# A change to a kernel

A Trainium2 kernel in raw Bass. Each change is traced through the code before it is run; then its result is given, and at the end why.

## The inputs

From the reference program:

~~~python
D_MODEL = 1024
BATCH = 1
SEQ = 256
DEPTH = 1
DEC_BATCH = 8
DEC_SEQ = 8
PAST_LEN = 256
PAGE_SIZE = 128
PLE_DIM = 256
BRANCH_WIDTH = D_MODEL
A_WIDTH = BRANCH_WIDTH
A_GROUPS = 4
A_GROUP_WIDTH = A_WIDTH // A_GROUPS
CHUNK = 128
N_HEADS = 16
HEAD_DIM = BRANCH_WIDTH // N_HEADS
N_KV_HEADS = 4
HEADS_PER_KV = N_HEADS // N_KV_HEADS
CMP_LEN = 32
CMP_STRIDE = 16
CMP_HIDDEN = 256
SEL_LEN = 64
SEL_TOP = 16
SEL_QBLOCK = 64
WINDOW = 512
WIN_QBLOCK = 128
N_BUCKETS = 32
MAX_DISTANCE = 128
N_GROUPS = 4
EXPERTS_PER_GROUP = 8
N_EXPERTS = N_GROUPS * EXPERTS_PER_GROUP
TOP_K = 2
D_EXPERT = 512
MOE_BLOCK = 128
N_KV_SLOTS = 6
N_CACHE_SLOTS = 4
KV_COLS = N_KV_SLOTS * N_KV_HEADS * HEAD_DIM
NSA_GATE_COLS = 3 * N_HEADS
MERGE_GATE_COLS = 2 * D_MODEL
SPLIT_POINTS = (A_WIDTH, 2 * A_WIDTH, 2 * A_WIDTH + BRANCH_WIDTH,
                2 * A_WIDTH + BRANCH_WIDTH + KV_COLS,
                2 * A_WIDTH + BRANCH_WIDTH + KV_COLS + NSA_GATE_COLS)
EPS = 1e-6
NEG = -1e30
~~~

The reference program's inputs, by name, type and shape:

~~~text
x_prompt: float32 [1, 256, 1024]
x_sample: float32 [8, 8, 1024]
cache_kv: float32 [1, 21, 128, 4, 4, 64]
state_win_kv: float32 [1, 8, 256, 2, 4, 64]
page_table: int32 [8, 2]
p_prompt: float32 [1, 1, 256, 256]
p_sample: float32 [1, 8, 8, 256]
rel_bias: float32 [32, 16]
norm_mix: float32 [1, 1024]
w_in: float32 [1, 1024, 6704]
v_norm: float32 [1, 1024]
w_spatial: float32 [1, 4, 128, 128]
b_spatial: float32 [1, 4, 128]
pe_cmp: float32 [1, 2, 32, 64]
w_phi1: float32 [1, 2, 2048, 256]
w_phi2: float32 [1, 2, 256, 64]
w_branch: float32 [1, 2, 1024, 1024]
w_out: float32 [1, 1024, 1024]
norm_ffn: float32 [1, 1024]
w_router_group: float32 [1, 1024, 4]
b_router_group: float32 [1, 4]
w_router_expert: float32 [1, 1024, 32]
b_router_expert: float32 [1, 32]
w_exp_gate: float32 [1, 32, 1024, 512]
w_exp_up: float32 [1, 32, 1024, 512]
w_exp_down: float32 [1, 32, 512, 1024]
norm_ple: float32 [1, 1024]
w_ple_gate: float32 [1, 1024, 1024]
w_ple_proj: float32 [1, 256, 1024]
final_norm: float32 [1024]
~~~

## The kernel

This version passes the check below. Parts that the changes do not touch are left out, as marked.

~~~python
from contextlib import ExitStack
import numpy as np
import concourse.bass as bass
from concourse import mybir
F32 = mybir.dt.float32
I32 = mybir.dt.int32
U32 = mybir.dt.uint32
ALU = mybir.AluOpType
ACT = mybir.ActivationFunctionType
AX = mybir.AxisListType
D = 1024
KT = D // 128
# ... lines 13 to 23 left out
NE, EPG, NG, DE = 32, 8, 4, 512
# ... lines 25 to 29 left out
TILES = ((0, 128), (128, 128), (256, 64))
# ... lines 31 to 63 left out
def psum_plan():
# ... lines 65 to 75 left out
    before, jobs = jobs, []
# ... lines 77 to 111 left out
    def assign(some, banks):
        for n, (name, releases) in enumerate(some):
            bank = banks[n % len(banks)]
# ... lines 115 to 136 left out
def build(nc, x_prompt, x_sample, cache_kv, state_win_kv, page_table, p_prompt, p_sample, rel_bias,
# ... lines 138 to 147 left out
    with ExitStack() as ctx:
        def sb(name, shape, dt=F32):
            return ctx.enter_context(nc.sbuf_tensor(name, shape, dt))
        def sem(name):
            return ctx.enter_context(nc.semaphore(name))
        def scratch(name, shape, dt=F32):
            return nc.dram_tensor(name, shape, dt, kind="Internal").ap()
        ps = ctx.enter_context(nc.psum_tensor("ps", [128, 8, 512], F32))
# ... lines 156 to 166 left out
        stat = sb("stat", [128, 5, 4, 3])
# ... lines 168 to 203 left out
        xn2 = reg_x[:, 0:3072].rearrange("p (t n) -> p t n", t=3)
# ... lines 205 to 207 left out
        ye = [reg_x[:, a:a + 512] for a in (7168, 4096)]
        xg = reg_x[:, 3072:3584]
# ... lines 210 to 242 left out
        p_in = reg_pc[:, 0:768].rearrange("p (t n) -> p t n", t=3)
# ... lines 244 to 265 left out
        bank_full = [sem(f"bank_full{i}") for i in range(8)]
        bank_read = [sem(f"bank_read{i}") for i in range(8)]
        chunk_in = [sem(f"chunk_in{i}") for i in range(9)]
        x_in, diag_ready = [sem(f"x_in{i}") for i in range(3)], sem("diag_ready")
        rs_ready, h_ready = sem("rs_ready"), sem("h_ready")
        ident_in, cst_sem, rows_in, table_in = sem("ident_in"), sem("cst_in"), sem("rows_in"), sem("table_in")
        rel_row, small_w = sem("rel_row"), sem("small_w")
        br_in, w2_in, pg_in = sem("br_in"), sem("w2_in"), [sem(f"pg_in{i}") for i in range(2)]
        selw_ready, sel_turned, selT_ready, combined = sem("selw_ready"), sem("sel_turned"), sem("selT_ready"), sem("combined")
        x_main, cb_shifted = sem("x_main"), sem("cb_shifted")
        hist_in = [sem(f"hist_in{i}") for i in range(NB)]
        keys_in = [sem(f"keys_in{i}") for i in range(2)]
        values_in = [sem(f"values_in{i}") for i in range(2)]
        tab_out, bias_in, mask_in, gate_out, gate_in = sem("tab_out"), sem("bias_in"), sem("mask_in"), sem("gate_out"), sem("gate_in")
        kv_out, out_done = sem("kv_out"), sem("out_done")
        stat_init, sq_done, var_ready, rms_ready, rstd_ready = sem("stat_init"), sem("sq_done"), sem("var_ready"), sem("rms_ready"), sem("rstd_ready")
        xn_dve, xn_act, normed = sem("xn_dve"), sem("xn_act"), sem("normed")
        pe_row, h1_pad, b1_ready = sem("pe_row"), sem("h1_pad"), sem("b1_ready")
        qs_zero, csub, cexp, pc_ready = sem("qs_zero"), sem("csub"), sem("cexp"), sem("pc_ready")
        pp_in, x1_done, kcp_ready, wr_ready = sem("pp_in"), sem("x1_done"), sem("kcp_ready"), sem("wr_ready")
        normalised = sem("normalised")
# ... lines 287 to 293 stand in the diff
            sem("sel_ready"), sem("gathered"), sem("xe_ready"), sem("up_done"), sem("silu_done"), sem("sg_ready"),
            sem("turned"), sem("he_ready"),
# ... lines 296 to 302 stand in the diff
        gain_e_in = sem("gain_e_in")
        blank, blanked, row_put, row_in = sem("blank"), sem("blanked"), sem("row_put"), sem("row_in")
        block = ctx.enter_context(nc.Block())
        def filled(eng, job):
            bank, full, _, _ = plan[job]
            eng.wait_ge(bank_full[bank], full)
            return ps[:, bank, :]
        def release(ins, job):
            ins.then_inc(bank_read[plan[job][0]], 1)
        def evacuated(eng, job):
            bank, _, _, read = plan[job]
            eng.wait_ge(bank_read[bank], read)
# ... lines 315 to 330 left out
        def _(sp):
# ... lines 332 to 434 left out
            with sp.If(most > SLOTS):
                sp.wait_ge(down_done, NE)
                with sp.Fori(0, NE) as e:
                    sp.wait_ge(ov["down"], e * EXTRA + 1)
# ... lines 439 to 442 left out
                sp.wait_ge(ov["down"], NE * EXTRA + 1)
        @block.tensor
        def _(pe):
            def begin(job):
                bank, _, read, _ = plan[job]
                if read:
                    pe.wait_ge(bank_read[bank], read)
# ... lines 450 to 466 left out
            def turned_tile(t):
                t0, rows = TILES[t]
                for half in range(2):
                    pe.wait_ge(x2_done, 2 * t + half + 1)
                    out = begin(("hT3", t, half))
                    for k in range(4):
                        c0 = 512 * half + 128 * k
# ... lines 474 to 693 left out
            def gm_parts(first, count):
                for n in range(first, first + count):
# ... lines 696 to 700 left out
                    c0 = 512 * k + 128 * (m % 4)
# ... lines 702 to 705 left out
            def u_parts(first, count):
                for n in range(first, first + count):
# ... lines 708 to 712 left out
                    c0 = 512 * k + 128 * m
# ... lines 714 to 722 left out
            for i in range(19):
# ... lines 724 to 730 left out
                first = 16 + 2 * i if i < 14 else 44 + 2 * (i - 16)
                if fill:
                    v_part(first)
                if 2 <= i <= 17:
                    j, pair, hh, qt, w_ = unit(i - 2)
                    pe.wait_ge(p_ready, i - 1)
                    for n in range(qt + 1):
                        out = begin(("pt", i - 2, n))
                        for part in range(4):
                            c0 = 512 * n + 128 * part
# ... lines 741 to 744 left out
                if i >= 3:
# ... lines 746 to 750 left out
                    for s in range(2):
                        for kt in range(n_kt):
                            for a in range(2):
                                g, c0 = 2 * pair + a, 128 * ((2 * a + s) * n_kt + kt)
# ... lines 755 to 874 left out
            def turned_half(t, half):
# ... lines 876 to 878 left out
                for k in range(4):
                    c0 = 512 * half + 128 * k
                    last = pe.transpose(out[:, rows * k:rows * k + rows], x[0:rows, t, c0:c0 + 128], ident[0:rows, 0:rows])
                finish(last, ("hT2", t, half))
            def routed(t, half):
                t0, rows = TILES[t]
# ... lines 885 to 887 left out
                out = ps[:, plan[("router", t)][0], :]
# ... lines 889 to 924 left out
            pe.wait_ge(p_in_s, 32)
            for k in range(2):
                turned_p = begin(("ppT", k))
                for t, (t0, rows) in enumerate(TILES):
                    last = pe.transpose(turned_p[:, t0:t0 + rows], p_in[0:rows, t, 128 * k:128 * k + 128], ident[0:rows, 0:rows])
                finish(last, ("ppT", k))
            pe.wait_ge(assigned, 2)
            pe.matmul(out[:, 32:64], upper, chosen[:, 1, :], start=False, stop=False)
# ... lines 933 to 942 stand in the diff
                for m in range(4):
                    last = pe.transpose(ps[:, bank, 128 * m:128 * m + 128], xg[:, 128 * m:128 * m + 128], ident)
                last.then_inc(s_done, 1)
            def turn_sel(i, bank):
                pe.wait_ge(selw_ready, i + 1)
                for t, (t0, rows) in enumerate(TILES):
                    last = pe.transpose(ps[:, bank, t0:t0 + rows], selw[0:rows, t, :], ident[0:rows, 0:rows])
# ... lines 950 to 966 left out
            def down(w_down, hb, out, rows=(0, 1, 2, 3), sg_count=None):
# ... lines 968 to 972 left out
                        last = pe.matmul(out[64 * c:64 * c + 64, :], hb[:, m, :], w[:, m, 512 * c:512 * c + 512],
                                         start=(m == 0), stop=(m == 3))
                return last
            rank_bank = plan["rank"][0]
# ... lines 977 to 987 stand in the diff
                w_gate, w_up = EXPERT_SLOTS[p % 3][0:2]
                first, last_one = keep == -1, keep == 3
                if keep is not None and keep >= 2:
                    pe.wait_ge(selT_ready, keep - 1)
                pe.wait_ge(xe_ready, e + 1)
# ... lines 993 to 1005 stand in the diff
                else:
                    down(slots[w_down], he[1 - par], ps[:, 5 - par, :], (2, 3), e + 1).then_inc(down_done, 1)
                turn_once(ps[:, 6, :]).then_inc(turned, 1)
                if keep in (0, 1, 2):
                    turn_sel(keep, 2 + par)
            def before_down(i, p):
                e, turn_no = i * 6 + p - 1, i * 2 + (p - 1) // 3 + 1
                pe.wait_ge(he_ready, e + 1)
                pe.wait_ge(ye_ready, e + 1)
                slot = EXPERT_SLOTS[(p - 1) % 3][2]
                pe.wait_ge(chunk_in[slot], (turn_no + uses[slot]) * 16)
# ... lines 1017 to 1026 left out
            combine(0, ye[1]).then_inc(combined, 1)
            before_down(NE // 6, NE % 6)
            down(slots[EXPERT_SLOTS[(NE - 1) % 3][2]], he[1], ps[:, 5, :]).then_inc(down_done, 1)
            pe.wait_ge(ye_ready, NE + 1)
            combine(1, ye[0]).then_inc(combined, 1)
            def last_stage():
                pe.wait_ge(ye_ready, NE + 2)
                combine(2, ye[1])
# ... lines 1035 to 1047 left out
            with pe.Else():
                pe.sem_inc(ov["down"], 1)
                pe.wait_ge(ye_ready, NE + 2)
                with pe.Fori(0, NE) as e:
                    for blk in range(EXTRA):
# ... lines 1053 to 1058 stand in the diff
                            pe.wait_ge(ov["chunk1"], (e + 1) * 16)
                            pe.wait_ge(ov["chunk2"], (e + 1) * 16)
                        pe.wait_ge(ov["xe"], n)
                        gate_up(slots[1], slots[2], xe[0], ps[:, 4, :]).then_inc(ov["up"], 1)
                        pe.wait_ge(ov["sg"], n)
                        turn(ps[:, 6, :]).then_inc(ov["turned"], 1)
                        pe.wait_ge(ov["he"], n)
                        down(slots[7], he[0], ps[:, 5, :]).then_inc(ov["down"], 1)
                pe.wait_ge(ov["ye"], NE * EXTRA + 1)
                last_stage()
        @block.scalar
        def _(act):
            chain = [0]
            def link(ins):
                chain[0] += 1
                ins.then_inc(act_chain, 1)
                act.wait_ge(act_chain, chain[0])
# ... lines 1076 to 1080 left out
            def squares(n, src, junk, tile_ready=None):
                act.wait_ge(stat_init, 1)
                for t, (_, rows) in enumerate(TILES):
                    if tile_ready:
                        tile_ready(t)
                    act.activation(junk[0:rows, t, :], src[t][0:rows, :], ACT.Square,
                                   accum_out=stat[0:rows, n, 0, t:t + 1]).then_inc(sq_done, 1)
                act.wait_ge(var_ready, n + 1)
                act.activation(stat[:, n, 2, :], stat[:, n, 1, :], ACT.Sqrt).then_inc(rms_ready, 1)
            def load_sqrt(n):
                act.wait_ge(stat_init, 1)
                link(act.activation(stat[:, n, 2, :], stat[:, 4 if n == 0 else n, 0, :], ACT.Sqrt))
            load_sqrt(0)
            evacuated(act, "cols")
            for k in range(1, KT, 2):
                if k < 7:
                    t = k // 2
                    rows = TILES[t][1]
                    act.wait_ge(x_in[t], 16)
                    act.activation(xn[0:rows, t, :], x[0:rows, t, :], ACT.Square,
                                   accum_out=stat[0:rows, 0, 0, t:t + 1]).then_inc(sq_done, 1)
                src = filled(act, ("hT", k))
                release(act.activation(hT[:, k, :], src[:, 0:N], ACT.Copy, scale=cols[:, k:k + 1]), ("hT", k))
            act.wait_ge(var_ready, 1)
            act.activation(stat[:, 0, 2, :], stat[:, 0, 1, :], ACT.Sqrt).then_inc(rms_ready, 1)
            src = filled(act, ("kv", 0, 1))
            act.wait_ge(rs_ready, 1)
            release(act.activation(kvc[:, :, :, 1, :], src.rearrange("p (s g d) -> p s g d", s=2, g=G), ACT.Copy, scale=rtok[:, 1:2]), ("kv", 0, 1))
            for c in (1, 2):
                src = filled(act, ("kv", c, 1))
                release(act.activation(kvp[:, 1, c - 1, :], src, ACT.Copy, scale=stat[:, 0, 3, 1:2]), ("kv", c, 1))
# ... lines 1112 to 1145 left out
            def copy_v(n):
# ... lines 1147 to 1149 left out
                if t == 2:
                    for half in range(2):
                        c0 = 512 * c + 256 * half
# ... lines 1153 to 1215 left out
            for t, (_, rows) in enumerate(TILES):
# ... lines 1217 to 1227 left out
            def square_row_sums(t):
                rows = TILES[t][1]
                act.wait_ge(x1_done, 2 * (0, 2, 1)[t] + 2)
                act.activation(xn2[0:rows, t, :], x[0:rows, t, :], ACT.Square,
                               accum_out=stat[0:rows, 2, 0, t:t + 1]).then_inc(sq_done, 1)
            def copy_turned(t, half):
                t0, rows = TILES[t]
                src = filled(act, ("hT2", t, half))
                release(act.activation(hT[:, 4 * half:4 * half + 4, t0:t0 + rows],
                                       src[:, 0:4 * rows].rearrange("p (k n) -> p k n", k=4), ACT.Copy), ("hT2", t, half))
            def root(group, ts):
                act.wait_ge(var_ready, 3 + group)
                act.activation(stat[:, 2, 2, ts], stat[:, 2, 1, ts], ACT.Sqrt).then_inc(rms_ready, 1)
# ... lines 1241 to 1243 left out
            for c in range(2):
                src = filled(act, ("xo", c, 2))
                release(act.activation(xo_half[:, c, :], src[64:128, 0:256], ACT.Copy), ("xo", c, 2))
# ... lines 1247 to 1253 left out
            act.activation(xn2[:, 1, :].rearrange("p (c m q) -> p c m q", c=2, m=4), x[:, 1, :].rearrange("p (c q m) -> p c m q", c=2, m=4),
                           ACT.Copy, scale=stat[:, 2, 3, 1:2]).then_inc(xn_act, 1)
            for k in range(2):
                src = filled(act, ("ppT", k))
                release(act.activation(pT[:, k, :], src[:, 0:N], ACT.Copy), ("ppT", k))
# ... lines 1259 to 1263 left out
            act.activation(dl, dl, ACT.Exp).then_inc(dexp, 1)
            def activated(i, par, last_one=False):
                e = i * 2 + par
                act.wait_ge(up_done, e + 1)
# ... lines 1268 to 1274 stand in the diff
                    act.wait_ge(ye_out[par], i * 16)
# ... lines 1276 to 1282 stand in the diff
            activated(1, 0)
            result(0, 1, True)
            activated(1, 1)
            result(1, 0)
            with act.Fori(2, NE // 2 - 1) as i:
# ... lines 1288 to 1297 left out
            act.activation(ye[1], ps[:, 5, :], ACT.Copy).then_inc(ye_ready, 1)
            act.wait_ge(ranked, 1)
            most = act.value_load(route[:, :].bitcast(I32)[0:1, 1019:1020], min_val=0, max_val=N)
            with act.If(most > SLOTS):
                act.wait_ge(combined, 2)
                act.sem_inc(ov["ye"], 1)
                with act.Fori(0, NE) as e:
# ... lines 1305 to 1311 stand in the diff
                        act.wait_ge(ov["out"], n)
                        act.activation(ye[0], ps[:, 5, :], ACT.Copy).then_inc(ov["ye"], 1)
                act.wait_ge(ov["ye"], NE * EXTRA + 1)
            load_sqrt(3)
            act.wait_ge(up_done, NE)
            for t, (t0, rows) in enumerate(TILES):
                if t == 1:
                    src = filled(act, ("cb", 2))
                    release(act.activation(cb_half, src[64:128, :], ACT.Copy), ("cb", 2))
                    evacuated(act, ("cb", 2))
                    act.sem_inc(cb_shifted, 1)
                for c in range(2):
                    src = filled(act, ("pp", c, t))
                    release(act.activation(pp[0:rows, t, 512 * c:512 * c + 512], src[0:rows, :], ACT.Copy), ("pp", c, t))
                act.wait_ge(x2_done, 2 * t + 2)
                act.activation(xn2[0:rows, t, :], x[0:rows, t, :], ACT.Square,
                               accum_out=stat[0:rows, 3, 0, t:t + 1]).then_inc(sq_done, 1)
                src = filled(act, ("hT3", t, 1))
                for k in range(4):
                    ins = act.activation(hT[:, 4 + k, t0:t0 + rows], src[:, rows * k:rows * k + rows], ACT.Copy, scale=cols[:, 20 + k:21 + k])
                release(ins, ("hT3", t, 1))
            act.wait_ge(var_ready, 5)
            act.activation(stat[:, 3, 2, :], stat[:, 3, 1, :], ACT.Sqrt).then_inc(rms_ready, 1)
            act.wait_ge(rstd_ready, 6)
            for t in range(3):
                rows = TILES[t][1]
                rs = stat[0:rows, 3, 3, t:t + 1]
                for c in range(2):
                    src = filled(act, ("pg", c, t))
                    if t == 2:
                        for half in range(2):
                            c0 = 512 * c + 256 * half
                            release(act.activation(pgate[0:64, t, c0:c0 + 256], src[64 * half:64 * half + 64, 0:256], ACT.Sigmoid,
                                                   scale=stat[64 * half:64 * half + 64, 3, 3, 2:3]), ("pg", c, t))
# ... lines 1346 to 1348 left out
                act.activation(ysb[0:rows, t, :], x[0:rows, t, :], ACT.Square,
                               accum_out=stat[0:rows, 4, 0, t:t + 1]).then_inc(sq_done, 1)
                act.wait_ge(var_ready, 6 + t)
                act.activation(stat[:, 4, 2, t:t + 1], stat[:, 4, 1, t:t + 1], ACT.Sqrt).then_inc(rms_ready, 1)
        @block.vector
        def _(dve):
            chain = [0]
            def link(ins):
                chain[0] += 1
                ins.then_inc(dve_chain, 1)
                dve.wait_ge(dve_chain, chain[0])
            def rstd(n, squared=None, count=None, ts=slice(0, 3)):
                dve.wait_ge(sq_done, squared or 3 * (n + 1))
                dve.tensor_scalar(stat[:, n, 1, ts], stat[:, n, 0, ts], 1.0 / D, EPS, ALU.mult, ALU.add).then_inc(var_ready, 1)
                dve.wait_ge(rms_ready, count or n + 1)
                dve.reciprocal(stat[:, n, 3, ts], stat[:, n, 2, ts]).then_inc(rstd_ready, 1)
                dve.wait_ge(rstd_ready, count or n + 1)
            dve.memset(stat[:, :, 0, :], 1.0).then_inc(stat_init, 1)
# ... lines 1367 to 1375 left out
            for t, (_, rows) in enumerate(TILES):
                dve.tensor_scalar(diag[0:rows, t, :], ident[0:rows, :], stat[0:rows, 0, 3, t:t + 1], None, ALU.mult).then_inc(diag_ready, 1)
# ... lines 1378 to 1384 left out
            for c in range(3):
# ... lines 1386 to 1391 left out
                for half in range(2):
                    c0, part = 512 * c + 256 * half, slice(64 * half, 64 * half + 64)
# ... lines 1394 to 1423 left out
            for par in range(2):
                rows = slice(64 * par, 64 * par + 64)
                dve.tensor_copy(kcp[rows, :, par, 0:NC], kcT[rows, :, 0, :]).then_inc(kcp_ready, 1)
# ... lines 1427 to 1484 left out
            dve.tensor_tensor(bn, bn, bs[:, PAST:PAST + NQ].unsqueeze(1).broadcast_to([128, NB * NB, NQ]), ALU.add).then_inc(bsn_ready, 1)
# ... lines 1486 to 1536 left out
            for b in range(NB + 1):
# ... lines 1538 to 1550 left out
                if b < NB:
# ... lines 1552 to 1554 left out
                    release(dve.tensor_tensor(buf[:, :, 0:256].rearrange("p s (l t) -> p s l t", l=2),
                                              src.rearrange("p (s l t) -> p s l t", s=2, l=2), bias, ALU.add), ("ss", b))
                    src = filled(dve, ("sn", b))
                    release(dve.tensor_tensor(buf[:, :, 256:320], src[:, 0:128].rearrange("p (s t) -> p s t", s=2),
                                              bsn[:, b, :].unsqueeze(1).broadcast_to([128, 2, 64]), ALU.add), ("sn", b))
# ... lines 1560 to 1583 left out
            for t, (_, rows) in enumerate(TILES):
                dve.scalar_tensor_tensor(out=v[t][0:rows, :], in0=v[t][0:rows, :], scalar=stat[0:rows, 1, 3, t:t + 1],
                                         in1=gain_v[0:rows, :], op0=ALU.mult, op1=ALU.mult).then_inc(v_ready, 1)
            dve.wait_ge(bmix_ready, 2)
            for m in range(KT):
                src = filled(dve, ("mx", m))
                job = ("mx", m)
                ins = dve.tensor_tensor(mix_tmp, src[:, 0:N], bmix[:, m // 2, :], ALU.add)
                release(ins, job)
                bank, _, read, _ = plan[job]
                dve.wait_ge(bank_read[bank], read + 1)
# ... lines 1595 to 1601 left out
            for m in range(KT):
                src = filled(dve, ("br", 1, m))
                dve.wait_ge(gm_ready, 2)
                evacuated(dve, ("br", 0, m))
# ... lines 1606 to 1612 stand in the diff
            dve.wait_ge(br_in, 64)
            dve.tensor_tensor(wr[:, :, :], wr[:, :, :], cols[:, 8:16].unsqueeze(2).broadcast_to([128, KT, 40]), ALU.mult).then_inc(wr_ready, 1)
            def add_half(t, c):
                src = filled(dve, ("xo", c, t))
                if t < 2:
                    xs = x[:, t, 512 * c:512 * c + 512]
                    release(dve.tensor_tensor(xs, xs, src, ALU.add), ("xo", c, t))
# ... lines 1620 to 1623 left out
                release(dve.tensor_tensor(xs, xs, src[0:64, 0:256], ALU.add), ("xo", c, 2))
                evacuated(dve, ("xo", c, 2))
                xs = x[0:64, 2, 512 * c + 256:512 * c + 512]
                dve.tensor_tensor(xs, xs, xo_half[:, c, :], ALU.add).then_inc(x1_done, 1)
            def copy_turned(t, half):
                t0, rows = TILES[t]
# ... lines 1630 to 1642 left out
            rank_a = route[:, 920:1016].rearrange("p (e t) -> p e t", e=NE)
            rank12, w_more, dest_more = route[:, 108:114], route[:, 114:120], route[:, 120:126]
            mostf = route[:, 1018:1019]
            stored, w_main, we1, we = route[:, 0:6], route[:, 6:12], route[:, 12:15], route[:, 15:18]
# ... lines 1647 to 1650 left out
            def choose(tiles, ts):
                n = len(tiles)
                for t in tiles:
                    rows = TILES[t][1]
                    src = filled(dve, ("router", t))
                    release(dve.scalar_tensor_tensor(out=logits[0:rows, t, :], in0=src[0:rows, 0:40],
                                                     scalar=stat[0:rows, 2, 3, t:t + 1], in1=biasr[0:rows, :],
                                                     op0=ALU.mult, op1=ALU.add), ("router", t))
# ... lines 1659 to 1672 left out
                link(dve.tensor_reduce(se8[:, ts, :], prod[:, ts, :].rearrange("p t (g j) -> p t j g", g=4), AX.X, ALU.add))
# ... lines 1674 to 1678 left out
                link(dve.scalar_tensor_tensor(out=e12[:, :, ts], in0=gf[:, ts].unsqueeze(1).broadcast_to([128, 2, n]),
                                              scalar=float(EPG), in1=i12[:, :, ts], op0=ALU.mult, op1=ALU.add))
# ... lines 1681 to 1686 left out
                return dve.tensor_tensor(aa[:, ts, :], a12[:, 0, ts, :], a12[:, 1, ts, :], ALU.add)
            add_half(0, 0)
            add_half(0, 1)
            copy_turned(0, 0)
            add_half(2, 0)
# ... lines 1692 to 1702 stand in the diff
            add_half(1, 1)
            copy_turned(1, 1)
            rstd(2, 9, 4, slice(1, 2))
# ... lines 1706 to 1711 stand in the diff
                                         ALU.is_equal)
            def times_gain(out, bank=7):
                return dve.tensor_tensor(out.rearrange("p (c m) n -> p m c n", c=2),
# ... lines 1715 to 1720 stand in the diff
            release(dve.tensor_copy(ranks, src[:, 0:96].rearrange("p (t e) -> p t e", t=3)), "rank")
# ... lines 1722 to 1727 stand in the diff
                link(dve.tensor_tensor(tmp, a_, ranks, ALU.mult))
                link(dve.tensor_reduce(i1, tmp, AX.X, ALU.add))
                rk = rank12[:, 3 * k:3 * k + 3]
                link(dve.tensor_scalar(rk, i1, -1.0, None, ALU.add))
                link(dve.scalar_tensor_tensor(out=place[:, 3 * k:3 * k + 3], in0=rk, scalar=float(NE), in1=e_, op0=ALU.mult, op1=ALU.add))
            dve.tensor_copy(placei, place).then_inc(ranked, 1)
            dve.wait_ge(gexp, 1)
            link(dve.tensor_reduce(den, lg4, AX.X, ALU.add))
            link(dve.reciprocal(pg, den))
            dve.wait_ge(dexp, 1)
            link(dve.tensor_scalar(den, dl, 1.0, None, ALU.add))
# ... lines 1739 to 1741 left out
            for k, (e_, a_) in enumerate(((e1, a1), (e2, a2))):
                rk, wm, wk = rank12[:, 3 * k:3 * k + 3], w_more[:, 3 * k:3 * k + 3], (w1_, w2_)[k]
                link(dve.tensor_scalar(stored[:, 3 * k:3 * k + 3], e_, float(STORED), None, ALU.is_lt))
# ... lines 1745 to 1747 left out
                dve.tensor_tensor(w_main[:, 3 * k:3 * k + 3], wk, stored[:, 3 * k:3 * k + 3], ALU.mult)
                link(dve.tensor_scalar(i1, rk, -float(SLOTS), 0.0, ALU.add, ALU.max))
                link(dve.scalar_tensor_tensor(out=dest_more[:, 3 * k:3 * k + 3], in0=e_, scalar=float(MORE), in1=i1, op0=ALU.mult, op1=ALU.add))
            dve.tensor_copy(route[:, :].bitcast(U32)[:, 126:132], dest_more).then_inc(ranked, 1)
            dve.wait_ge(ranked, 3)
            def slot_rows():
                dve.wait_ge(row_in, 32)
                dve.tensor_scalar(slot_row[:, :].bitcast(U32), slot_row[:, :], cst[:, K_HALF:K_HALF + 1], None, ALU.add).then_inc(ranked, 1)
            def weigh_slots(n):
# ... lines 1757 to 1759 left out
                link(dve.tensor_tensor(we, we, we1, ALU.add))
                for t in range(3):
                    ins = dve.tensor_scalar(selw[:, t, :].rearrange("p (a n) -> p a n", a=2),
                                            iota[:, 0:SLOTS].unsqueeze(1).broadcast_to([128, 2, SLOTS]),
                                            rank_a[:, e, t:t + 1], we[:, t:t + 1], ALU.is_equal, ALU.mult)
                ins.then_inc(selw_ready, 1)
            def expert_steps(i, par, last_one=False, keep=None, first=False):
                e = i * 2 + par
                if keep is not None:
                    weigh_slots(keep)
                if not last_one and keep != 2:
                    dve.wait_ge(gathered, e + 1)
                    select(e + 2, sel[par], 0).then_inc(sel_ready, 1)
                dve.wait_ge(silu_done, e + 1)
                dve.wait_ge(up_done, e + 1)
# ... lines 1775 to 1780 stand in the diff
                dve.tensor_copy(he[par].rearrange("p m n -> p (m n)"), ps[:, 6, 0:256]).then_inc(he_ready, 1)
                if first:
                    slot_rows()
                if keep is not None:
                    dve.wait_ge(sel_turned, keep + 1)
                    dve.tensor_copy(selT[keep], ps[:, 2 + par, 0:N]).then_inc(selT_ready, 1)
            expert_steps(0, 0, first=True)
# ... lines 1788 to 1795 left out
            for t, (_, rows) in enumerate(TILES):
                dve.wait_ge(rows_back[t], 32)
                for k in range(2):
                    dve.scalar_tensor_tensor(out=x[0:rows, t, :], in0=gath[k][t][0:rows, :], scalar=w_main[0:rows, 3 * k + t:3 * k + t + 1],
                                             in1=x[0:rows, t, :], op0=ALU.mult, op1=ALU.add).then_inc(x_main, 1)
                    dve.wait_ge(x_main, 2 * t + k + 1)
            most = dve.value_load(route[:, :].bitcast(I32)[0:1, 1019:1020], min_val=0, max_val=N)
            with dve.If(most > SLOTS):
                dve.wait_ge(ye_ready, NE + 2)
                with dve.Fori(0, NE) as e:
# ... lines 1806 to 1811 stand in the diff
                        dve.tensor_tensor(sg.rearrange("p (m q) -> p m q", m=4), sg.rearrange("p (m q) -> p m q", m=4),
                                  ps[64:128, 4, :].rearrange("p (q m) -> p m q", m=4), ALU.mult).then_inc(ov["sg"], 1)
                        dve.wait_ge(ov["turned"], n)
                        dve.tensor_copy(he[0].rearrange("p m n -> p (m n)"), ps[:, 6, 0:256]).then_inc(ov["he"], 1)
                        dve.wait_ge(ov["down"], n + 1)
                dve.wait_ge(ov["rows"], 96)
                for t, (_, rows) in enumerate(TILES):
                    for k in range(2):
                        dve.scalar_tensor_tensor(out=x[0:rows, t, :], in0=gath[k][t][0:rows, :],
                                                 scalar=w_more[0:rows, 3 * k + t:3 * k + t + 1],
                                                 in1=x[0:rows, t, :], op0=ALU.mult, op1=ALU.add).then_inc(ov["added"], 1)
                        dve.wait_ge(ov["added"], 2 * t + k + 1)
            for t, (t0, rows) in enumerate(TILES):
                if t < 2:
                    for c in range(2):
                        xs = x[0:rows, t, 512 * c:512 * c + 512]
                        src = filled(dve, ("cb", t, c))
                        release(dve.tensor_tensor(xs, xs, src, ALU.add), ("cb", t, c))
                        evacuated(dve, ("cb", t, c))
                        dve.sem_inc(x2_done, 1)
                if t == 1:
                    xs = x[0:64, 2, 0:512]
                    src = filled(dve, ("cb", 2))
                    release(dve.tensor_tensor(xs, xs, src[0:64, :], ALU.add), ("cb", 2))
                    evacuated(dve, ("cb", 2))
                    dve.sem_inc(x2_done, 1)
                if t == 2:
                    dve.wait_ge(cb_shifted, 1)
                    xs = x[0:64, 2, 512:1024]
                    dve.tensor_tensor(xs, xs, cb_half, ALU.add).then_inc(x2_done, 1)
                    rstd(3, count=5)
                    dve.tensor_copy(stat[64:128, 3, 3, 2:3], stat[0:64, 3, 3, 2:3]).then_inc(rstd_ready, 1)
# ... lines 1844 to 1847 left out
            for t, (_, rows) in enumerate(TILES):
                for c in range(2):
# ... lines 1850 to 1854 left out
                    dve.tensor_tensor(xs, xs, part, ALU.add).then_inc(y_done, 1)
                dve.wait_ge(sq_done, 13 + t)
                dve.tensor_scalar(stat[:, 4, 1, t:t + 1], stat[:, 4, 0, t:t + 1], 1.0 / D, EPS, ALU.mult, ALU.add).then_inc(var_ready, 1)
                dve.wait_ge(rms_ready, 6 + t)
                link(dve.reciprocal(stat[:, 4, 3, t:t + 1], stat[:, 4, 2, t:t + 1]))
                dve.scalar_tensor_tensor(out=ysb[0:rows, t, :], in0=x[0:rows, t, :], scalar=stat[0:rows, 4, 3, t:t + 1],
                                         in1=gain_f[0:rows, :], op0=ALU.mult, op1=ALU.mult).then_inc(normalised, 1)
        @block.gpsimd
        def _(pool):
# ... lines 1864 to 1923 left out
            pool.dma_start(p_in[:, 0:2, :], p_prompt.rearrange("a b (t p) n -> p (a b t) n", p=128)).then_inc(p_in_s, 16)
            pool.dma_start(p_in[0:64, 2, :], p_sample.rearrange("a b t n -> (a b t) n")).then_inc(p_in_s, 16)
# ... lines 1926 to 1965 left out
            with pool.If(most > SLOTS):
                pool.sem_inc(ov["out"], 1)
                with pool.Fori(0, NE) as e:
                    for blk in range(EXTRA):
                        n = e * EXTRA + blk + 1
                        pool.wait_ge(ov["ye"], n + 1)
                        dst = more_rows[bass.ds(e, 1), SLOTS * blk:SLOTS * (blk + 1)].rearrange("a r n -> (a r) n")
                        pool.dma_start(halves(dst), ye[0]).then_inc(ov["stored"], 16)
                        pool.wait_ge(ov["stored"], n * 16)
# ... lines 1975 to 1977 left out
                pool.wait_ge(ov["added"], 6)
# ... lines 1979 to 2010 left out
~~~

## The check

Each version is built for the chip and then run in the instruction-level simulator with its race detector on. The run must end, and the outputs must be finite and agree with the reference within bounds. A version can fail by a data race, a semaphore race, a deadlock, NaN or inf, wrong values, a read of memory that it has not written, or a refusal by the build. The simulator fills memory that was never written with NaN and refuses most reads of bytes that still belong to an earlier tile.

## Change 1, to the kernel above

~~~diff
--- before.py
+++ after.py
@@ -287,7 +287,7 @@
         v_out, v_gelu, gm_ready = sem("v_out"), sem("v_gelu"), sem("gm_ready")
         neg_max, exp_done, p_ready, bsn_ready = sem("neg_max"), sem("exp_done"), sem("p_ready"), sem("bsn_ready")
         gain_v_in, ws_in_s, bmix_in, bmix_ready, v_ready = sem("gain_v_in"), sem("ws_in"), sem("bmix_in"), sem("bmix_ready"), sem("v_ready")
-        p_in_s, xn2_pad = sem("p_in"), sem("xn2_pad")
+        p_in_s, xg_added, xg_half = sem("p_in"), sem("xg_added"), sem("xg_half")
         gexp_in, gexp, dexp_in, dexp, assigned, ranked = sem("gexp_in"), sem("gexp"), sem("dexp_in"), sem("dexp"), sem("assigned"), sem("ranked")
         xg_ready, xg_turned = sem("xg_ready"), sem("xg_turned")
         sel_ready, gathered, xe_ready, up_done, silu_done, sg_ready, turned, he_ready, down_done, ye_ready, ye_out = (
@@ -296,7 +296,7 @@
             sem("down_done"), sem("ye_ready"),
             [sem(f"ye_out{i}") for i in range(2)])
         ov = {n: sem("more_" + n) for n in ("chunk0", "chunk1", "chunk2", "sel", "gathered", "xg", "xg_turned", "xe", "up", "silu", "sg", "turned", "he",
-                                            "down", "ye", "stored", "out", "rows", "added")}
+                                            "down", "ye", "added_rows", "xg_half", "stored", "out", "rows", "added")}
         rows_back = [sem(f"rows_back{i}") for i in range(3)]
         gain_f_in, x2_done, y_done = sem("gain_f_in"), sem("x2_done"), sem("y_done")
         act_chain, dve_chain, page_in = sem("act_chain"), sem("dve_chain"), sem("page_in")
@@ -933,10 +933,15 @@
             finish(pe.matmul(out[:, 96:128], ones, chosen[:, 1, :], start=False, stop=True), "rank")
             def gather(bufs, out, s_ready, count, s_done):
                 pe.wait_ge(s_ready, count)
-                for t in range(3):
+                for t in range(2):
                     for c in range(2):
-                        last = pe.matmul(out[64 * c:64 * c + 64, :], bufs[:, t, :], xn2[:, t, 512 * c:512 * c + 512],
-                                         start=(t == 0), stop=(t == 2))
+                        pe.matmul(out[64 * c:64 * c + 64, :], bufs[:, t, :], xn2[:, t, 512 * c:512 * c + 512],
+                                  start=(t == 0), stop=False)
+                for c in range(2):
+                    c0 = 512 * c
+                    pe.matmul(out[64 * c:64 * c + 64, 0:256], bufs[0:64, 2, :], xn2[0:64, 2, c0:c0 + 256], start=False, stop=True)
+                    last = pe.matmul(ps[64 * c:64 * c + 64, 6, 256:512], bufs[64:128, 2, :], xn2[64:128, 2, c0 + 256:c0 + 512],
+                                     start=True, stop=True)
                 last.then_inc(s_done, 1)
             def turn_rows(s_ready, count, s_done, bank=7):
                 pe.wait_ge(s_ready, count)
@@ -977,11 +982,11 @@
             for bank in range(8):
                 if bank != rank_bank:
                     pe.wait_ge(bank_read[bank], plan["expert loop"][bank])
-            pe.wait_ge(xn2_pad, 1)
-            pe.wait_ge(xn_dve, 2)
+            pe.wait_ge(xn_dve, 3)
             pe.wait_ge(xn_act, 1)
             gather(sel[0], ps[:, 0, :], sel_ready, 1, gathered)
             evacuated(pe, "rank")
+            pe.wait_ge(xg_added, 1)
             turn_rows(xg_ready, 1, xg_turned)
             def expert(i, p, keep=None):
                 e, par, turn_no = i * 6 + p, p % 2, i * 2 + p // 3 + 1
@@ -993,13 +998,15 @@
                 for slot in (w_gate, w_up):
                     pe.wait_ge(chunk_in[slot], (turn_no + uses[slot]) * 16)
                 gate_up(slots[w_gate], slots[w_up], xe[par], ps[:, 2 + par, :]).then_inc(up_done, 1)
+                if not first:
+                    before_down(i, p)
                 if not last_one:
                     gather(sel[1 - par], ps[:, 1 - par, :], sel_ready, e + 2, gathered)
                 if not first:
-                    before_down(i, p)
                     w_down = EXPERT_SLOTS[(p - 1) % 3][2]
                     down(slots[w_down], he[1 - par], ps[:, 5 - par, :], (0, 1))
                 if not last_one:
+                    pe.wait_ge(xg_added, e + 2)
                     turn_rows(xg_ready, e + 2, xg_turned)
                 if first:
                     pe.wait_ge(sg_ready, 1)
@@ -1053,6 +1060,7 @@
                         n = e * EXTRA + blk + 1
                         gather(sel[0], ps[:, 4, :], ov["sel"], n, ov["gathered"])
                         pe.wait_ge(ov["ye"], n)
+                        pe.wait_ge(ov["added_rows"], n)
                         turn_rows(ov["xg"], n, ov["xg_turned"], 5)
                         if blk == 0:
                             pe.wait_ge(ov["chunk0"], (e + 1) * 16)
@@ -1268,7 +1276,8 @@
                 act.activation(sg.rearrange("p (m q) -> p q m", m=4), ps[0:64, 2 + par, :].rearrange("p (q m) -> p q m", m=4), ACT.Silu).then_inc(silu_done, 1)
                 if not last_one:
                     act.wait_ge(gathered, e + 2)
-                    act.activation(xg, ps[:, 1 - par, :], ACT.Copy).then_inc(xg_ready, 1)
+                    act.activation(xg[:, 256:512], ps[:, 6, 256:512], ACT.Copy).then_inc(xg_half, 1)
+                    act.activation(xg[:, 0:256], ps[:, 1 - par, 0:256], ACT.Copy).then_inc(xg_ready, 1)
             def result(i, par, first=False):
                 act.wait_ge(down_done, i * 2 + par + 1)
                 if not first:
@@ -1276,7 +1285,8 @@
                 act.activation(ye[par], ps[:, 4 + par, :], ACT.Copy).then_inc(ye_ready, 1)
             act.sem_inc(ye_ready, 2)
             act.wait_ge(gathered, 1)
-            act.activation(xg, ps[:, 0, :], ACT.Copy).then_inc(xg_ready, 1)
+            act.activation(xg[:, 256:512], ps[:, 6, 256:512], ACT.Copy).then_inc(xg_half, 1)
+            act.activation(xg[:, 0:256], ps[:, 0, 0:256], ACT.Copy).then_inc(xg_ready, 1)
             activated(0, 0)
             activated(0, 1)
             result(0, 0, True)
@@ -1305,7 +1315,8 @@
                     for blk in range(EXTRA):
                         n = e * EXTRA + blk + 1
                         act.wait_ge(ov["gathered"], n)
-                        act.activation(xg, ps[:, 4, :], ACT.Copy).then_inc(ov["xg"], 1)
+                        act.activation(xg[:, 256:512], ps[:, 6, 256:512], ACT.Copy).then_inc(ov["xg_half"], 1)
+                        act.activation(xg[:, 0:256], ps[:, 4, 0:256], ACT.Copy).then_inc(ov["xg"], 1)
                         act.wait_ge(ov["up"], n)
                         act.activation(sg.rearrange("p (m q) -> p q m", m=4), ps[0:64, 4, :].rearrange("p (q m) -> p q m", m=4), ACT.Silu).then_inc(ov["silu"], 1)
                         act.wait_ge(ov["down"], n + 1)
@@ -1606,7 +1617,6 @@
                 release(dve.tensor_tensor(gmT[1][:, m, :], src[:, 0:N], gmT[1][:, m, :], ALU.mult), ("br", 1, m))
                 evacuated(dve, ("br", 1, m))
                 dve.tensor_tensor(mergedT[:, m, :], mergedT[:, m, :], gmT[1][:, m, :], ALU.add).then_inc(normed, 1)
-            dve.memset(xn2[64:128, 2, :], 0.0).then_inc(xn2_pad, 1)
             dve.memset(wr[:, :, 4:8], 0.0)
             dve.memset(biasr[:, 4:8], -3e38)
             link(dve.memset(route[:, 0:120], 0.0))
@@ -1692,11 +1702,13 @@
             add_half(2, 1)
             copy_turned(2, 0)
             rstd(2, 8, 3, slice(0, 3, 2))
-            for t in (0, 2):
-                rows = TILES[t][1]
-                dve.tensor_scalar(xn2[0:rows, t, :].rearrange("p (c m q) -> p c m q", c=2, m=4),
-                                  x[0:rows, t, :].rearrange("p (c q m) -> p c m q", c=2, m=4),
-                                  stat[0:rows, 2, 3, t:t + 1], None, ALU.mult).then_inc(xn_dve, 1)
+            dve.tensor_scalar(xn2[:, 0, :].rearrange("p (c m q) -> p c m q", c=2, m=4),
+                              x[:, 0, :].rearrange("p (c q m) -> p c m q", c=2, m=4),
+                              stat[:, 2, 3, 0:1], None, ALU.mult).then_inc(xn_dve, 1)
+            for r in range(2):
+                dve.tensor_scalar(xn2[64 * r:64 * r + 64, 2, :].rearrange("p (c m q) -> p c m q", c=2, m=4)[:, :, 2 * r:2 * r + 2, :],
+                                  x[0:64, 2, :].rearrange("p (c q m) -> p c m q", c=2, m=4)[:, :, 2 * r:2 * r + 2, :],
+                                  stat[0:64, 2, 3, 2:3], None, ALU.mult).then_inc(xn_dve, 1)
             add_half(1, 0)
             link(choose((0, 2), slice(0, 3, 2)))
             dve.tensor_tensor(route[:, 920:952], aa[:, 0, :], aa[:, 2, :], ALU.add).then_inc(assigned, 1)
@@ -1706,6 +1718,7 @@
             choose((1,), slice(1, 2)).then_inc(assigned, 1)
             src = filled(dve, "rank")
             link(dve.tensor_tensor(rank_a.rearrange("p e t -> p t e"), aa, src[:, 0:96].rearrange("p (t e) -> p t e", t=3), ALU.mult))
+            link(dve.tensor_copy(rank_a[64:128, :, 2], rank_a[0:64, :, 2]))
             def select(e, buf, first):
                 return dve.tensor_tensor(buf, iota[:, first:first + SLOTS].unsqueeze(1).broadcast_to([128, 3, SLOTS]),
                                          rank_a[:, bass.ds(e, 1), :].rearrange("p a t -> p (a t)").unsqueeze(2).broadcast_to([128, 3, SLOTS]),
@@ -1715,6 +1728,8 @@
                                          ps[:, bank, :].rearrange("p (m c n) -> p m c n", m=4, c=2),
                                          gain_e[:, :].rearrange("p (c m) -> p m c", c=2).unsqueeze(3).broadcast_to([128, 4, 2, SLOTS]),
                                          ALU.mult)
+            def add_rows(bank):
+                return dve.tensor_tensor(xg[:, 256:512], xg[:, 256:512], ps[:, bank, 256:512], ALU.add)
             select(0, sel[0], 0).then_inc(sel_ready, 1)
             select(1, sel[1], 0).then_inc(sel_ready, 1)
             link(dve.tensor_reduce(mostf, src[:, 96:128], AX.X, ALU.max))
@@ -1722,6 +1737,8 @@
             dve.tensor_copy(route[:, :].bitcast(I32)[:, 1019:1020], mostf).then_inc(ranked, 1)
             evacuated(dve, "rank")
             dve.wait_ge(gain_e_in, 16)
+            dve.wait_ge(xg_half, 1)
+            add_rows(0).then_inc(xg_added, 1)
             dve.wait_ge(xg_turned, 1)
             times_gain(xe[0]).then_inc(xe_ready, 1)
             for k, (e_, a_) in enumerate(((e1, a1), (e2, a2))):
@@ -1775,6 +1792,8 @@
                 dve.tensor_tensor(sg.rearrange("p (m q) -> p m q", m=4), sg.rearrange("p (m q) -> p m q", m=4),
                                   ps[64:128, 2 + par, :].rearrange("p (q m) -> p m q", m=4), ALU.mult).then_inc(sg_ready, 1)
                 if not last_one:
+                    dve.wait_ge(xg_half, e + 2)
+                    add_rows(1 - par).then_inc(xg_added, 1)
                     dve.wait_ge(xg_turned, e + 2)
                     times_gain(xe[1 - par]).then_inc(xe_ready, 1)
                 dve.wait_ge(turned, e + 1)
@@ -1806,6 +1825,8 @@
                     for blk in range(EXTRA):
                         n = e * EXTRA + blk + 1
                         select(e, sel[0], SLOTS * (blk + 1)).then_inc(ov["sel"], 1)
+                        dve.wait_ge(ov["xg_half"], n)
+                        add_rows(4).then_inc(ov["added_rows"], 1)
                         dve.wait_ge(ov["xg_turned"], n)
                         times_gain(xe[0], 5).then_inc(ov["xe"], 1)
                         dve.wait_ge(ov["silu"], n)
~~~

### Trace

1. Hunks in order.
 - Semaphore `xn2_pad` goes; `xg_added` and `xg_half` come.
 - `ov` gains `added_rows` and `xg_half`.
 - `gather`: t = 0, 1 stay. Tile 2 becomes two K=64 matmuls per c, one into `out[..., 0:256]`, one into bank 6 columns 256:512.
 - PE entry: `xn_dve` 3 instead of `xn2_pad` 1 and `xn_dve` 2; a new wait `xg_added` 1.
 - `expert`: `before_down` moves ahead of `gather`; a new wait `xg_added` e+2.
 - PE overflow: a wait on `ov["added_rows"]`.
 - ACT, three places: the `xg` copy is split, bank 6 first (`xg_half`), gather bank 0:256 second (`xg_ready`).
 - DVE: the memset of `xn2[64:128, 2, :]` goes; tile 2 of `xn2` is written in two partition halves; `rank_a[64:128, :, 2]` is copied; `add_rows` is defined and called in three places with banks 0, 1-par and 4.

2. Does the folded tile 2 hold what the matmuls read? For r=0, `[:, :, 0:2, :]` covers m=0,1 with q=128, so columns 512c to 512c+255 on partitions 0:64. For r=1, m=2,3 gives columns 512c+256 to 512c+511 on partitions 64:128, from `x[0:64, 2, :]`. The matmuls read `xn2[0:64, 2, c0:c0+256]` and `xn2[64:128, 2, c0+256:c0+512]`, exactly those bytes. The blocks nobody writes after the memset's removal (partitions 64:128, m=0,1) are not read. `xn_dve` gets 1+2 = 3, matching the wait. The only printed wait on `xn2_pad` is removed with it.

3. Are the selectors valid on partitions 64:128 of tile 2? `link(dve.tensor_copy(rank_a[64:128, :, 2], rank_a[0:64, :, 2]))` follows the linked product and precedes both `select` calls. `select` writes all 128 partitions, so `bufs[64:128, 2, :]` matches the lower half. `selw` is turned only over `selw[0:rows, t, :]`, so the copied ranks do not reach the combine. Values stay right.

4. PSUM flags. At c=0, t=0 has start=True over bank 0's 512 columns, t=1 adds, and tile 2 adds to 0:256. Columns 256:512 never see stop=True. The printed rank group also reads columns 32:64 after a matmul with `stop=False`, and the Trainium skill's PSUM page gives the last-matmul flag no effect. Bank 6 gets start=True, which clears bits for that bank and those quadrants; its other user is the transpose in 0:256, which does not accumulate. c=0 and c=1 use different quadrants. Bank 6 receives gather writes from row tile 64 only, and the K=64 partner goes to another bank, so two row tiles do not meet. `last` is issued last, and matmuls complete in program order.

5. Who may still use bank 6 when `gather` writes it? At entry PE waits on every bank but `rank_bank`; the `evacuated(pe, "rank")` just before `turn_rows`, whose default bank is 7, fits rank in bank 7. Expert 0: ACT's bank 6 read of gather 1 precedes `xg_half` 1, DVE then raises `xg_added` 1, and PE waited on it. Expert 1: `before_down` waits `he_ready` 1, so DVE's read of `ps[:, 6, 0:256]` is over before gather 3. Expert 6 waits `he_ready` 6; expert 31 has no gather. `turn_once` into bank 6 follows the `xg_added` e+2 wait, hence after ACT's read. In overflow, `ov["added_rows"]` n precedes the turn and `ov["he"]` n precedes the next gather. PE against the readers of bank 6 is ordered.

6. Does moving `before_down` earlier close a cycle? Expert e needs `he_ready` e. DVE's step e-1 needs `xg_half` e+1, `xg_turned` e+1 and `turned` e, all enabled by PE's expert e-1. It needs `ye_ready` e; with the initial 2, that is result e-3, and ACT performs it before `activated(e-1)` is due. For e=1 the value 2 suffices. `up_done` e+1 is posted before these waits. The chunk load's waits are left out, so its dependency on later work cannot be read. At start, DVE issues selects 0 and 1, releases rank, then waits `xg_half` 1, which needs only gather 1. No cycle is visible.

7. Is `xg` itself ordered? ACT writes 256:512, DVE waits `xg_half` before its in-place add, and ACT's second copy touches 0:256 only. PE waits both counters before `turn_rows`. The next ACT write waits for `gathered`, raised after those transposes on PE. These bytes are ordered.

8. What touches the gather bank at the same time? On the first trip ACT runs:
 `act.activation(xg[:, 256:512], ps[:, 6, 256:512], ACT.Copy).then_inc(xg_half, 1)`
 `act.activation(xg[:, 0:256], ps[:, 0, 0:256], ACT.Copy).then_inc(xg_ready, 1)`
 DVE runs `dve.wait_ge(xg_half, 1)`, then `add_rows(0)`, which reads `ps[:, 0, 256:512]` on all 128 partitions. `xg_half` fires when the first copy ends and says nothing of ACT's second copy, which reads bank 0. DVE has no wait on `xg_ready` and ACT has none on `xg_added`. Two engines therefore read bank 0, all four quadrants, with no order. The columns are disjoint, but the Trainium skill's PSUM page counts by bank and quadrant and says a ScalarE read against a VectorE read collides, disjoint columns included, with wrong data for the readers.

9. Does a later line separate them? In `expert_steps`, DVE waits `xg_half` e+2 and reads bank 1-par; ACT's copy of bank 1-par, 0:256 follows its `xg_half` copy. For e=0 that is bank 1, for e=1 bank 0, and for e=30 bank 1. The preceding `sg` multiply may or may not delay DVE, but orders nothing. Overflow repeats it with `add_rows(4)` against `ps[:, 4, 0:256]`. The printed reads of `("cb", 2)` and `("xo", c, 2)` split partitions 0:64 and 64:128, which are different quadrants; this one does not.

10. Other operands: `add_rows` has one PSUM input and one SBUF input, fp32, legal for DVE. The partition-shifting writes start at 64 with one tensor input.

11. Weighing: values, counters, bank 6 and the wait cycle close. The remaining fault is the unordered ACT and DVE reading of the gather bank, first at bank 0, repeated for every gather. It is a conflict by the hardware rule; the doubt is whether the check counts two reads. The forecast is a PSUM bank conflict.

Verdict before the run: it fails with a data race (chance of passing: 42 in 100).

### Result

The version failed with a data race.

~~~text
PsumBankConflict: PSUM bank conflict (core 0): DVE READ(ps) and the earlier Activation READ(ps) both use PSUM bank 0, partitions 0-31, and nothing orders them: the earlier instruction is Activation instruction #249 and engine DVE is only synchronized with Activation instructions through #248.
Prior Instruction I-4872 : ACT Activation out=[dt.float32@reg_xh_set+3072:[[12032, 128], [1, 256]]] in=[dt.float32@ps_set:[[4096, 128], [1, 256]], 0, 1, 0] func=ActivationFunctionType.Copy  update:S[xg_ready]++1
Current Instruction I-6023 : DVE TensorTensor wait:S[xg_half]>=1 out=[dt.float32@reg_xh_set+3328:[[12032, 128], [1, 256]]] in=[dt.float32@reg_xh_set+3328:[[12032, 128], [1, 256]], dt.float32@ps_set+256:[[4096, 128], [1, 256]]] op=AluOpType.add  update:S[xg_added]++1
~~~

## Trying a fix

Steps 8 and 9 found it: I-4872 is ACT's `xg_ready` copy, Activation #249; I-6023 is `add_rows(0)`, waiting only through #248, the `xg_half` copy. One repair is to make all three `add_rows` calls wait for the second copy's counter, `xg_ready` or `ov["xg"]`.

~~~diff
--- before.py
+++ after.py
@@ -1739,4 +1739,5 @@
             dve.wait_ge(gain_e_in, 16)
             dve.wait_ge(xg_half, 1)
+            dve.wait_ge(xg_ready, 1)
             add_rows(0).then_inc(xg_added, 1)
             dve.wait_ge(xg_turned, 1)
@@ -1794,4 +1795,5 @@
                 if not last_one:
                     dve.wait_ge(xg_half, e + 2)
+                    dve.wait_ge(xg_ready, e + 2)
                     add_rows(1 - par).then_inc(xg_added, 1)
                     dve.wait_ge(xg_turned, e + 2)
@@ -1827,4 +1829,5 @@
                         select(e, sel[0], SLOTS * (blk + 1)).then_inc(ov["sel"], 1)
                         dve.wait_ge(ov["xg_half"], n)
+                        dve.wait_ge(ov["xg"], n)
                         add_rows(4).then_inc(ov["added_rows"], 1)
                         dve.wait_ge(ov["xg_turned"], n)
~~~

Each `add_rows` now follows both ACT copies of its gather, so the two reads of bank 0, 1 or 4 are ordered. The counts equal those PE already waits for before `turn_rows`, and ACT's second copy needs nothing from `add_rows`, so no cycle is added. The remaining risk is a fault the first one hid: the earlier `before_down` against left-out chunk loads, or the matmul into columns of bank 6 that share it with `turn_once`. Chance of passing: 82 in 100.

The patched version passed the check.

The run bears out that waiting for both ACT copies orders the `add_rows` reads that the check met; no output shows whether it entered the overflow branch, so for `add_rows(4)` the order rests on the printed waits. The patched version was not run on a chip. The patch cures the fault. It gives up the overlap of the add with ACT's second copy and makes DVE's `xg_half` waits redundant. The wait on the second copy's counter is not the only repair: issuing that copy before the `xg_half` one would order the reads too, though no run tried it. No run tested any one of the three hunks alone.

## Why change 1 failed

The deciding rule is that accesses to PSUM by two different engines must be ordered by bank and quadrant, reads against reads and disjoint columns included. The PSUM page of the Trainium skill states it, and the check applies it. In the kernel before the change only ACT's copy read a gather's result, so there was no such pair.

A chip would be harmed whenever the reads overlap: that page reports `PSUM_COLLISION`, status 1004 and wrong data for colliding readers. Not run on a chip here.

The trace in hindsight. Step 8 decided it: it named both instructions, the bank and the missing wait behind `xg_half`, the same pair as the message. Step 9 rightly carried it to the later gathers and the overflow loop; the failing run stopped at the first pair, so it shows nothing of those. Step 11's open doubt, "whether the check counts two reads", is settled: it does. Step 6 rested on left-out lines for the chunk loads, and the failing run does not confirm its reading of the cycle. The patched version keeps the early `before_down` and the PE waits on `xg_added`, and passed, so those closed no cycle there. Step 5's placing of rank in bank 7 was an inference.

To carry over. When one copy out of PSUM is split between ScalarE and VectorE, check that a wait puts one engine's reads of each bank and quadrant after the other's, in either direction. Here that means VectorE waiting for ScalarE's last read of the bank. Disjoint columns and read-only access do not excuse the pair.
